# A change to a kernel

A Trainium2 kernel in raw Bass. Each change is traced through the code before it is run; then its result is given, and at the end why.

## The inputs

From the reference program:

~~~python
D_MODEL = 1024
BATCH = 1
SEQ = 256
DEPTH = 1
N_MIXERS = 4
EPS = 1e-6
CONV_WIDTH = 31
HGRN_EXPAND = 128
HGRN_HEADS = D_MODEL // HGRN_EXPAND
HGRN_CHUNK = 64
POOL_WINDOWS = (2, 4, 8, 16)
POOL_GROUPS = len(POOL_WINDOWS)
POOL_DIM = D_MODEL // POOL_GROUPS
SB_HEADS = 16
SB_HEAD_DIM = D_MODEL // SB_HEADS
SB_BLOCK = 128
MOE_GROUPS = 4
MOE_EXPERTS_PER_GROUP = 8
MOE_EXPERTS = MOE_GROUPS * MOE_EXPERTS_PER_GROUP
MOE_TOP_K = 2
MOE_HIDDEN = D_MODEL // 2
MOE_BLOCK = 128
DEPTH_2 = 2
N_A = DEPTH_2 // 2
N_B = DEPTH_2 - N_A
H_A = 16
NOPE_A = 64
ROPE_A = 32
V_A = 64
Q_LORA = 768
KV_LORA = 256
WIDTH_A = H_A * V_A
QBLOCK = 128
H_B = 16
HD_B = 64
WIDTH_B = H_B * HD_B
MOBA_BLOCK = 256
MOBA_TOPK = 3
QCHUNK = 8
THETA = 10000.0
LN_EPS = 1e-5
RMS_EPS = 1e-6
ALPHA = (2 * DEPTH_2) ** 0.25
BETA = (8 * DEPTH_2) ** (-0.25)
_drawn_inputs = setup_inputs
def setup_inputs(seed=0):
    out = dict(first_inputs(seed))
    for name, value in second_inputs(seed + 1).items():
        if name != "x":
            out[name + "_2"] = value
    return out
def setup_inputs(seed=0):
    import zlib
    import numpy as np
    out = dict(_drawn_inputs(seed))
    spreads = {}
    factors = {'ada_b': 3.007,
     'norm_mix_g': 5.403,
     'conv_b_in': 8.0,
     'conv_b_dw': 7.356,
     'conv_ln_g': 4.909,
     'conv_ln_b': 6.692,
     'moe_b_rg': 8.0,
     'moe_b_re': 8.0,
     'mla_q_norm_2': 8.0,
     'mla_kv_norm_2': 8.0}
    for name, (base, spread) in spreads.items():
        noise = np.random.default_rng([zlib.crc32(name.encode()), seed]).standard_normal(out[name].shape)
        drawn = base * np.exp(spread * noise) if base else spread * noise
        out[name] = __import__('jax').numpy.asarray(drawn.astype(out[name].dtype))
    for name, factor in factors.items():
        out[name] = (out[name] * factor).astype(out[name].dtype)
    return out
~~~

## The kernel

This version passes the check below. Parts that the changes do not touch are left out, as marked.

~~~python
from contextlib import ExitStack
import numpy as np
import concourse.bass as bass
from concourse import mybir
ALU = mybir.AluOpType
ACT = mybir.ActivationFunctionType
F32 = mybir.dt.float32
I32 = mybir.dt.int32
AX = mybir.AxisListType
P = 128
T = 256
NT = T // P
D = 1024
KD = D // P
TAPS = 31
EXPERTS = 32
# ... lines 17 to 19 left out
KF = HIDDEN // P
SLOTS_A = 2 * T
WIN = 64
# ... lines 23 to 28 left out
HEADS = 16
NOPE, ROPE = 64, 32
QK = NOPE + ROPE
HD = 64
KQ = 768 // P
KKV = 256 // P
SCALE_A = QK ** -0.5
SCALE_B = HD ** -0.5
SLOT = 4096
RING = 9
RING_C = 7
BODY = 3
LOOPS = EXPERTS // BODY
# ... lines 42 to 47 stand in the diff
R_IOTA2 = P + SLOTS_A
R_COLS = 2 * P + SLOTS_A
A_MASK, A_COS, A_SIN = 0, T, 2 * T
A_COLS = 3 * T
B_COS, B_SIN, B_ROT = 0, T, 2 * T
B_COLS = 2 * T + P
LOT0 = [("ada_b", 48), ("conv_b_in", 16), ("norm_mix_g", 8), ("norm_ffn_g", 8), ("final_g", 8),
# ... lines 55 to 66 left out
def two_blocks(nc, A, out):
    with ExitStack() as ctx:
        def sb(name, shape, dt=F32):
            return ctx.enter_context(nc.sbuf_tensor(name, shape, dt))
        sems = {}
        def sem(name):
            if name not in sems:
                sems[name] = ctx.enter_context(nc.semaphore(name))
            return sems[name]
        R0 = RING * SLOT
        R = R0 + KD * T
# ... lines 78 to 84 left out
        ps = [ctx.enter_context(nc.psum_tensor(f"bank{i}", [P, 512], F32)) for i in range(8)]
# ... lines 86 to 94 left out
        xT = area(R0, KD, T)
# ... lines 96 to 122 left out
        qh = area(RING_C * SLOT, HEADS, T)
        kh = area((RING_C + 1) * SLOT, HEADS, T)
        cq = area(R, KQ + KKV, T)
        gate = area(R + 2048, KD, T)
# ... lines 127 to 129 left out
        raw = area(R + 6144, 4, 2 * T)
        prob = area(R + 8192, 4, 3 * P)
        prob_t = area(R + 9728, 4, 3 * P)
        ac = arena[:, R + 11264:R + 11264 + A_COLS]
# ... lines 134 to 139 left out
        kb = area(RING_C * SLOT + 2048, KD, T)
# ... lines 141 to 145 left out
        def slot(s, k=KD, n=512):
            return arena[:, s * SLOT:s * SLOT + k * n].rearrange("p (k n) -> p k n", k=k)
        use, fills, reads = {}, [0] * 8, [0] * 8
        def plan(name, b, readers=1, counted=1):
            use[name] = (b, fills[b], reads[b], reads[b] + readers)
            fills[b] += counted
            reads[b] += readers
# ... lines 153 to 176 left out
        for j in range(KD):
            plan(("gather", j), j % 4)
        BEFORE_EXPERTS = list(reads)
        for n in range(4):
            plan(("acc", n), 4 + n, readers=2, counted=0)
        plan("ms3", 7)
        for j in range(KQ + KKV):
            plan(("cq", j), j % 4)
# ... lines 185 to 199 stand in the diff
                    for j in range(KD):
                        plan(("raw", n, j), j % 4)
# ... lines 202 to 209 stand in the diff
                if 0 <= i - 2 < HEADS:
                    plan(("pt", layer, i - 2), 2 + i % 2)
                if 0 <= i - 3 and (i - 3) % 2 == 0:
                    plan(("o", layer, (i - 3) // 2), 4 + (i - 3) // 2 % 2)
            for j in range(KD):
                plan(("proj2", layer, j), j % 4)
            plan(("mean2", layer), 6, readers=0)
            plan(("var2", layer), 7)
# ... lines 218 to 220 left out
        def may_fill(pe, name):
            b, _, before, _ = use[name]
            if before:
                pe.wait_ge(sem(f"bank{b}_read"), before)
            return ps[b]
        def filled(eng, name):
            b, n, _, _ = use[name]
            eng.wait_ge(sem(f"bank{b}_full"), n + 1)
            return ps[b]
        def full(name):
            return sem(f"bank{use[name][0]}_full")
        def read(name):
            return sem(f"bank{use[name][0]}_read")
        def moved(eng, name):
            b, _, _, after = use[name]
            eng.wait_ge(sem(f"bank{b}_read"), after)
        def cols(w, lo, n, k=KD):
            return w[:, lo:lo + n].rearrange("(k p) n -> p k n", p=P)
        chunks = []
        def chunk(name, s, parts, last):
            chunks.append((name, s, parts, last))
# ... lines 242 to 245 left out
        for i, (kind, n) in enumerate(order):
# ... lines 247 to 253 left out
            else:
                chunk((kind, n), s, [(slot(s), cols(A["conv_w_out"][0], 512 * n, 512))], ("proj1", 4 * n + 3))
        CHUNKS_A = len(chunks)
        assert CHUNKS_A % RING == 0
        def next_c():
            return (RING_C - 1 + len(chunks) - CHUNKS_A) % RING_C
        mw = A["mla_w_in_2"][0]
        for n in range(2):
            s = next_c()
# ... lines 263 to 274 stand in the diff
        for kind, w in (("kv", A["moba_w_kv_2"]), ("in", A["moba_w_in_2"][0])):
            for n in range(4):
                s = next_c()
# ... lines 278 to 284 stand in the diff
            chunk(("wo", 1, n), s, [(slot(s), cols(A["moba_w_o_2"][0], 512 * n, 512))], ("proj2", 1, 4 * n + 3))
        landed, place, count = {}, {}, [0] * RING
        for i, (name, s, parts, _) in enumerate(chunks):
            if i == CHUNKS_A:
                EXPERT_BASE = list(count)
                for e in range(EXPERTS):
                    for m in range(3):
# ... lines 292 to 294 left out
        def arrived(eng, name):
            eng.wait_ge(sem(f"slot{place[name]}"), landed[name])
            return place[name]
# ... lines 298 to 300 left out
        GU_BANK, Y_BANK, T_BANK = ps[0], ps[1], ps[2]
        ACC = ps[4:8]
# ... lines 303 to 311 left out
        def _(sp):
            sp.dma_start(x_tok, A["x"][0].rearrange("(t p) n -> p t n", p=P)).then_inc(sem("x_in"), 16)
            sp.wait_ge(sem("rows_in"), 16 * (len(LOT0) + len(LOT1) + 2))
            def load(i):
                _, s, parts, _ = chunks[i]
                for dst, src in parts:
                    sp.dma_start(dst, src).then_inc(sem(f"slot{s}"), 16)
# ... lines 319 to 370 left out
        def _(pool):
# ... lines 372 to 374 left out
            for j in range(KD):
                for w in range(PE_TAPS):
                    if made >= DIAGS:
                        pool.wait_ge(sem("diag_used"), made - DIAGS + 1)
                    pool.tensor_scalar(diag[:, made % DIAGS, :], ident, col("dw", w * KD + j), 0.0,
                                       ALU.mult, ALU.add).then_inc(sem("diag_ready"), 1)
# ... lines 381 to 388 left out
            def window(e, r, b, ready):
                place = e if r == 0 else e + (4 + EXPERTS * r)
                ranks = small[:, P * r:P * (r + 1)].rearrange("p (q e) -> p q e", q=2 * NT)
                pool.tensor_copy(own[:, b, :].unsqueeze(2), ranks[:, :, bass.ds(e, 1)]).then_inc(sem("own_ready"), 1)
                pool.wait_ge(sem("own_ready"), e + 1 if r == 0 else e * 3 + (EXPERTS + r))
                at = pool.value_load(table[0:1, bass.ds(place, 1)], min_val=0, max_val=SLOTS_A)
                pool.tensor_copy(xw[b], xg[:, :, bass.ds(at, WIN)])
                for t in range(NT):
                    ins = pool.tensor_scalar(weighted[b][:, t, :], rc[:, R_IOTA2:R_IOTA2 + P], own[:, b, t:t + 1],
                                             own[:, b, NT + t:NT + t + 1], ALU.is_equal, ALU.mult)
                ins.then_inc(ready, 1)
# ... lines 400 to 407 left out
            with pool.If(overflow(pool)):
                pool.wait_ge(sem("combined"), 1)
                with pool.Fori(0, EXPERTS) as e:
                    for r in range(1, 4):
                        pool.wait_ge(sem("over_done"), e * 3 + r)
                        window(e, r, 0, sem("over_window"))
# ... lines 414 to 423 stand in the diff
                b = n % 4
                pool.tensor_scalar(prob[:, b, 0:P], prob[:, b, 0:P], srec[:, b, 0:1], 0.0, ALU.mult, ALU.add)
                pool.tensor_scalar(prob[:, b, P:3 * P], prob[:, b, P:3 * P], srec[:, b, 1:2], 0.0,
                                   ALU.mult, ALU.add).then_inc(sem("probs_ready"), 1)
            for i in range(HEADS):
                scale_probs(i)
# ... lines 430 to 438 left out
        def _(act):
# ... lines 440 to 444 left out
            act.dma_start(consts[:, :], A["k_base"]).then_inc(sem("consts_in"), 16)
            for lot, names in ((0, LOT0), (1, LOT1)):
                at = 0
                for name, n in names:
                    act.dma_start(rows[at:at + n, lot, :], rows_of(name)).then_inc(sem("rows_in"), 16)
# ... lines 450 to 454 left out
            act.dma_start(brow[:, 0:GROUPS], A["moe_b_rg"]).then_inc(sem("router_in"), 16)
            act.dma_start(brow[:, GROUPS:GROUPS + EXPERTS], A["moe_b_re"]).then_inc(sem("router_in"), 16)
            def norm_std(name, n, eps):
                bank = filled(act, name)
                to = std if name in ("ms1", "var1", "ms2") else std2
# ... lines 460 to 527 left out
            for j in range(0, KD, 2):
                bank = filled(act, ("gather", j))
                act.activation(xg[:, j, 0:SLOTS_A], bank[:, :], ACT.Copy).then_inc(read(("gather", j)), 1)
            def silu(full_sem, n, done):
                act.wait_ge(full_sem, n)
                act.activation(silu_g, GU_BANK[WIN:2 * WIN, :], ACT.Silu).then_inc(done, 1)
            def move_turned(full_sem, n, b, done):
                act.wait_ge(full_sem, n)
                act.activation(turned_e[b], T_BANK[:, :], ACT.Copy).then_inc(done, 1)
# ... lines 537 to 551 left out
            act.dma_start(ac, A["k_mla"]).then_inc(sem("mla_in"), 16)
            act.dma_start(wrope, cols(mw, D, ROPE)).then_inc(sem("wrope_in"), 16)
            for j in range(KD):
                moved(act, ("acc", j // 2))
                act.activation(sq2[:, j, :], xT[:, j, :], ACT.Square).then_inc(sem("squared3"), 1)
            norm_std("ms3", D, eps6)
            for j in range(KQ + KKV):
                moved(act, ("cq", j))
                act.activation(sq2[:, j, :], cq[:, j, :], ACT.Square).then_inc(sem("squared5"), 1)
            norm_std("msq", KQ * P, eps6)
            act.wait_ge(sem("rstd_ready"), 5)
# ... lines 563 to 590 stand in the diff
                        act.activation(prob[:, b, 0:P], prob[:, b, 0:P], ACT.Exp, bias=smin[:, b, 0:1],
                                       scale=-1.0, accum_out=ssum[:, b, 0:1]).then_inc(sem("exp_done"), 1)
                        act.activation(prob[:, b, P:3 * P], prob[:, b, P:3 * P], ACT.Exp, bias=smin[:, b, 1:2],
                                       scale=-1.0, accum_out=ssum[:, b, 1:2]).then_inc(sem("exp_done"), 1)
                    if i >= 2:
                        n = i - 2
                        name = ("pt", layer, n)
                        bank = filled(act, name)
                        if n >= 4:
                            filled(act, ("o", layer, (n - 4) // 2))
                        act.activation(prob_t[:, n % 4, :], bank[:, 0:3 * P], ACT.Copy).then_inc(read(name), 1)
            def out_norm(layer):
                for j in range(KD):
                    act.wait_ge(sem("centred2"), KD * layer + j + 1)
                    act.activation(sq2[:, j, :], xT[:, j, :], ACT.Square).then_inc(sem("squared4"), 1)
                norm_std(("var2", layer), D, eps5)
                for j in range(KD):
                    act.wait_ge(sem("normed2"), KD * layer + j + 1)
                    to = final if layer else xT
                    act.activation(to[:, j, :], xT[:, j, :], ACT.Identity, bias=col("ln_b_2", KD * layer + j)) \
                        .then_inc(sem("layer_ready"), 1)
            attention(0)
            out_norm(0)
            act.dma_start(bc, A["k_moba"]).then_inc(sem("moba_in"), 16)
            for n in range(2):
                for j in range(KD):
                    name = ("raw", n, j)
                    bank = filled(act, name)
# ... lines 619 to 626 stand in the diff
                    else:
                        act.activation(v[:, w // 2, (w % 2) * 512:(w % 2 + 1) * 512], bank[:, :], ACT.Copy) \
                            .then_inc(read(name), 1)
            attention(1)
            out_norm(1)
            for t in range(NT):
                name = ("out", t, 1)
                bank = filled(act, name)
                act.activation(out_tok[:, t, 512:D], bank[:, :], ACT.Copy).then_inc(sem(f"out_ready{t}"), 1)
        @block.tensor
        def _(pe):
# ... lines 638 to 640 left out
            for j in range(KD):
                bank = may_fill(pe, ("x", j))
                for t in range(NT):
                    mm = pe.transpose(bank[:, t * P:(t + 1) * P], x_tok[:, t, j * P:(j + 1) * P], ident)
                mm.then_inc(full(("x", j)), 1)
            pe.wait_ge(sem("rows_in"), 16 * (len(LOT0) + len(LOT1) + 2))
            bank = may_fill(pe, "par")
            for lot, n, at in ((0, LOT0_ROWS, 0), (1, LOT1_ROWS, LOT0_ROWS), (2, DW_ROWS, COL["dw"]),
                               (3, DW_ROWS, COL["dw"] + DW_ROWS)):
                mm = pe.transpose(bank[:, at:at + n], rows[0:n, lot, :], ident[0:n, 0:n])
            mm.then_inc(full("par"), 1)
            def total(name, src, tiles, ready):
                bank = may_fill(pe, name)
                for k in range(tiles):
                    ready(k)
                    mm = pe.matmul(bank[:, 0:T], ones, src[:, k, :], start=(k == 0), stop=(k == tiles - 1))
                mm.then_inc(full(name), 1)
            def project(name, w, lo, m, rhs, k0=0, n=T, at=0, part=0, tiles=KD, done=True, ready=None):
                bank = ps[use[name][0]]
                for k in range(tiles):
                    if ready:
                        ready(k)
                    mm = pe.matmul(bank[part:part + m, at:at + n], w[:, k, lo:lo + m], rhs[:, k0 + k, :],
                                   start=(k == 0), stop=(k == tiles - 1))
                if done:
                    mm.then_inc(full(name), 1)
            total("ms1", sq, KD, lambda k: pe.wait_ge(sem("squared0"), k + 1))
            def ada(g):
                pe.wait_ge(sem("c_ready"), 1)
                bank = may_fill(pe, ("ada", g))
                for i in range(4):
                    w = slot(arrived(pe, ("ada", 4 * g + i)))
                    for k in range(KD):
                        for c in range(4):
                            mm = pe.matmul(bank[32 * c:32 * c + 32, i * P:(i + 1) * P], cact[:, k, :],
                                           w[:, k, c * P:(c + 1) * P], start=(k == 0), stop=(k == KD - 1),
                                           skip_group_check=True)
                mm.then_inc(full(("ada", g)), 1)
            def ada_columns(g):
                bank = may_fill(pe, ("mod", g))
                moved(pe, ("ada", g))
                for i in range(4):
                    mm = pe.transpose(bank[:, i * P:(i + 1) * P], ada_rows[:, i * P:(i + 1) * P], ident)
# ... lines 684 to 686 left out
            def glu(j):
                w = slot(arrived(pe, ("glu", j // 2)))
                may_fill(pe, ("glu_a", j))
                project(("glu_a", j), w, (j % 2) * P, P, h,
                        ready=(lambda k: pe.wait_ge(sem("h_ready"), k + 1)) if j == 0 else None)
                may_fill(pe, ("glu_g", j))
                project(("glu_g", j), w, 256 + (j % 2) * P, P, h)
            def convolve(j):
# ... lines 695 to 697 left out
                for w in range(PE_TAPS):
                    made = j * PE_TAPS + w
                    pe.wait_ge(sem("diag_ready"), made + 1)
                    mm = pe.matmul(bank[:, (j % 2) * T:(j % 2 + 1) * T], diag[:, made % DIAGS, :],
# ... lines 702 to 762 left out
            def gate_up(b, wu, wg):
                for k in range(KD):
                    for half, w in ((0, wu), (1, wg)):
                        mm = pe.matmul(GU_BANK[half * WIN:(half + 1) * WIN, :], xw[b][:, k, :], w[:, k, :],
                                       start=(k == 0), stop=(k == KD - 1), skip_group_check=True)
                return mm
            def turn(b):
                for t in range(NT):
                    lo = KF * WIN + t * P
                    pe.transpose(T_BANK[:, lo:lo + P], weighted[b][:, t, :], ident)
                for f in range(KF):
                    mm = pe.transpose(T_BANK[:, f * WIN:(f + 1) * WIN], hid[:, f * P:(f + 1) * P],
                                      ident[0:WIN, 0:WIN])
                return mm
            def down(b, w):
                for f in range(KF):
                    for half in range(2):
                        mm = pe.matmul(Y_BANK[half * WIN:(half + 1) * WIN, :], hid_t[b][:, f, :],
                                       w[:, f, half * 512:(half + 1) * 512], start=(f == 0), stop=(f == KF - 1),
                                       skip_group_check=True)
                return mm
            def combine(b):
                for j in range(4):
                    for half in range(2):
                        rows_ = slice(half * WIN, (half + 1) * WIN)
                        mm = pe.matmul(ACC[2 * half + j // 2][:, (j % 2) * T:(j % 2 + 1) * T],
# ... lines 789 to 822 left out
            with pe.If(overflow(pe)):
                with pe.Fori(0, EXPERTS) as e:
                    pe.wait_ge(sem("over_in"), e * 48 + 48)
                    for r in range(3):
                        n = e * 3 + (r + 1)
                        pe.wait_ge(sem("over_window"), n)
                        gate_up(0, slot(1), slot(0)).then_inc(sem("over_gate_up"), 1)
                        pe.wait_ge(sem("over_hidden"), n)
                        turn(0).then_inc(sem("over_turned"), 1)
                        pe.wait_ge(sem("over_turned_moved"), n)
                        down(0, slot(2, KF, D)).then_inc(sem("over_down"), 1)
# ... lines 834 to 836 left out
            for n in range(2):
                w = slot(arrived(pe, ("cq", n)))
                for j in range(4 * n, 4 * n + 4):
                    may_fill(pe, ("cq", j))
                    project(("cq", j), w, (j % 4) * P, P, xT,
                            ready=(lambda k: pe.wait_ge(sem("x_normed"), k + 1)) if j == 0 else None)
            total("msq", sq2, KQ, lambda k: pe.wait_ge(sem("squared5"), k + 1))
            bank = may_fill(pe, "mskv")
            for k in range(KKV):
                pe.wait_ge(sem("squared5"), KQ + k + 1)
                mm = pe.matmul(bank[:, 0:T], ones, sq2[:, KQ + k, :], start=(k == 0), stop=(k == KKV - 1))
            mm.then_inc(full("mskv"), 1)
# ... lines 849 to 859 stand in the diff
                for n in range(2):
                    name = ("v1", t, n)
                    bank = may_fill(pe, name)
                    for k in range(KKV):
                        pe.wait_ge(sem("latent_ready"), KQ + k + 1)
# ... lines 865 to 883 stand in the diff
                        name = ("s", layer, i)
                        bank = may_fill(pe, name)
                        q, k = q_of(i), k_of(i)
# ... lines 887 to 892 stand in the diff
                        bank = may_fill(pe, name)
                        pe.wait_ge(sem("probs_ready"), HEADS * layer + n + 1)
                        for c in range(3):
                            mm = pe.transpose(bank[:, c * P:(c + 1) * P], prob[:, n % 4, c * P:(c + 1) * P], ident)
                        mm.then_inc(full(name), 1)
                    if i >= 3:
                        n = i - 3
                        name = ("o", layer, n // 2)
                        at = HD * (n % 2)
                        bank = may_fill(pe, name) if n % 2 == 0 else ps[use[name][0]]
                        moved(pe, ("pt", layer, n))
                        pe.matmul(bank[at:at + HD, 0:T], v[:, 0, n * HD:(n + 1) * HD], prob_t[:, n % 4, 0:T],
                                  start=True, stop=False, skip_group_check=True)
                        mm = pe.matmul(bank[at:at + HD, P:T], v[:, 1, n * HD:(n + 1) * HD],
                                       prob_t[:, n % 4, T:3 * P], start=False, stop=True, skip_group_check=True)
                        if n % 2:
                            mm.then_inc(full(name), 1)
            def out_layer(layer):
                for n in range(2):
                    w = slot(arrived(pe, ("wo", layer, n)))
                    for j in range(4 * n, 4 * n + 4):
                        may_fill(pe, ("proj2", layer, j))
                        project(("proj2", layer, j), w, (j % 4) * P, P, o,
                                ready=(lambda k: moved(pe, ("o", layer, k))) if j == 0 else None)
                total(("mean2", layer), xT, KD, lambda k: moved(pe, ("proj2", layer, k)))
                total(("var2", layer), sq2, KD, lambda k: pe.wait_ge(sem("squared4"), KD * layer + k + 1))
# ... lines 919 to 932 stand in the diff
                bank = may_fill(pe, name)
                moved(pe, ("raw", n, j))
                pe.matmul(bank[:, 0:T], bc[:, B_ROT:B_ROT + P], raw_b[:, j, :], start=True, stop=True) \
                    .then_inc(full(name), 1)
            for n, kind in enumerate(("kv", "in")):
                for j in range(KD):
# ... lines 939 to 941 left out
                    project(("raw", n, j), w, (j % 4) * P, P, xT,
                            ready=(lambda k: pe.wait_ge(sem("layer_ready"), k + 1)) if n == j == 0 else None)
# ... lines 944 to 948 left out
                if n == 0:
                    ws = [slot(arrived(pe, (kind, 2))), slot(arrived(pe, (kind, 3)))]
                    for t in range(NT):
                        for half in range(2):
                            name = ("v2", t, half)
                            bank = may_fill(pe, name)
                            for k in range(KD):
                                mm = pe.matmul(bank[:, :], xT[:, k, t * P:(t + 1) * P], ws[half][:, k, :],
# ... lines 957 to 967 stand in the diff
                        for n in range(2):
# ... lines 969 to 975 stand in the diff
                    name = ("out", t, half)
                    bank = may_fill(pe, name)
                    for j in range(4):
                        pe.wait_ge(sem("layer_ready"), KD + 4 * half + j + 1)
                        mm = pe.transpose(bank[:, j * P:(j + 1) * P], final[:, 4 * half + j, t * P:(t + 1) * P], ident)
                    mm.then_inc(full(name), 1)
        @block.vector
        def _(dve):
            steps = [0]
            def then(ins):
                steps[0] += 1
                ins.then_inc(sem("vector_step"), 1)
                dve.wait_ge(sem("vector_step"), steps[0])
# ... lines 989 to 1000 left out
            for j in range(KD):
                bank = filled(dve, ("x", j))
                dve.tensor_copy(xT[:, j, :], bank[:, 0:T]).then_inc(read(("x", j)), 1)
            bank = filled(dve, "par")
            dve.tensor_copy(par[:, :], bank[:, 0:PAR]).then_inc(read("par"), 1)
# ... lines 1006 to 1034 left out
            def tap(pair, first_tap, last_tap):
                bank = ps[use[("conv", pair)][0]]
                for w in range(first_tap, last_tap):
                    for c in range(2):
# ... lines 1039 to 1044 left out
                        done = sem("conv_done") if w == taps - 1 else sem("tap_done")
                        to = bank[:, c * T:(c + 1) * T]
# ... lines 1047 to 1181 left out
            for r in range(1, 4):
                lo = EXPERTS + 4 + EXPERTS * (r - 1)
# ... lines 1184 to 1211 left out
            for j in range(KD):
                bank = ACC[j // 2]
                dve.scalar_tensor_tensor(out=xT[:, j, :], in0=bank[:, (j % 2) * T:(j % 2 + 1) * T],
                                         scalar=mod[:, 40 + j:41 + j], in1=xT[:, j, :],
                                         op0=ALU.mult, op1=ALU.add).then_inc(read(("acc", j // 2)), 1)
            rstd = rstd_of("ms3")
            for j in range(KD):
                moved(dve, ("acc", j // 2))
                dve.scalar_tensor_tensor(out=xT[:, j, :], in0=xT[:, j, :], scalar=col("final_g", j), in1=rstd,
                                         op0=ALU.mult, op1=ALU.mult).then_inc(sem("x_normed"), 1)
            for j in range(KQ + KKV):
                bank = filled(dve, ("cq", j))
                dve.tensor_copy(cq[:, j, :], bank[:, 0:T]).then_inc(read(("cq", j)), 1)
            rq = rstd_of("msq")
            for j in range(KQ):
                moved(dve, ("cq", j))
                dve.scalar_tensor_tensor(out=cq[:, j, :], in0=cq[:, j, :], scalar=col("mla_q_norm_2", j), in1=rq,
                                         op0=ALU.mult, op1=ALU.mult).then_inc(sem("latent_ready"), 1)
            rkv = rstd_of("mskv")
            for j in range(KKV):
                moved(dve, ("cq", KQ + j))
                dve.scalar_tensor_tensor(out=cq[:, KQ + j, :], in0=cq[:, KQ + j, :],
                                         scalar=col("mla_kv_norm_2", j), in1=rkv,
                                         op0=ALU.mult, op1=ALU.mult).then_inc(sem("latent_ready"), 1)
            swap = [(i + ROPE // 2) % ROPE for i in range(ROPE)]
            cosA = ac[NOPE:QK, A_COS:A_COS + T]
            sinA = ac[NOPE:QK, A_SIN:A_SIN + T]
            dve.wait_ge(sem("mla_in"), 16)
            moved(dve, "krope")
            k_raw, k_turn = raw[NOPE:QK, 3, 0:T], raw[NOPE:QK, 3, T:2 * T]
            then(dve.stream_shuffle(k_turn, k_raw, swap))
            then(dve.tensor_tensor(k_turn, k_turn, sinA, ALU.mult))
            then(dve.tensor_tensor(k_raw, k_raw, cosA, ALU.mult))
            dve.tensor_tensor(k_raw, k_raw, k_turn, ALU.add).then_inc(sem("krope_ready"), 1)
            for t in range(NT):
# ... lines 1247 to 1267 stand in the diff
                    if i < HEADS:
                        b = i % 4
                        name = ("s", layer, i)
                        bank = filled(dve, name)
                        if i >= 4:
                            filled(dve, ("pt", layer, i - 4))
                        dve.tensor_tensor_reduce(out=prob[:, b, 0:P], in0=bank[:, 0:P], in1=mask[:, P:T],
                                                 scale=-scale, scalar=3e38, op0=ALU.add, op1=ALU.min,
                                                 accum_out=smin[:, b, 0:1]).then_inc(sem("scores_part"), 1)
                        dve.wait_ge(sem("scores_part"), HEADS * layer + i + 1)
                        dve.tensor_tensor_reduce(out=prob[:, b, P:3 * P], in0=bank[:, P:3 * P], in1=mask,
                                                 scale=-scale, scalar=3e38, op0=ALU.add, op1=ALU.min,
                                                 accum_out=smin[:, b, 1:2]).then_inc(read(name), 1)
                    if 1 <= i <= HEADS:
                        b = (i - 1) % 4
                        dve.wait_ge(sem("exp_done"), 2 * (HEADS * layer + i))
                        dve.reciprocal(srec[:, b, :], ssum[:, b, :]).then_inc(sem("sum_inverse"), 1)
                    if i >= 5 and (i - 5) % 2 == 0 and (i - 5) // 2 < HEADS // 2:
                        merge(layer, (i - 5) // 2)
# ... lines 1287 to 1292 stand in the diff
                    name = ("proj2", layer, j)
                    bank = filled(dve, name)
                    dve.scalar_tensor_tensor(out=xT[:, j, :], in0=xT[:, j, :], scalar=ALPHA, in1=bank[:, 0:T],
                                             op0=ALU.mult, op1=ALU.add).then_inc(read(name), 1)
                name = ("mean2", layer)
                bank = filled(dve, name)
                for j in range(KD):
                    dve.scalar_tensor_tensor(out=xT[:, j, :], in0=bank[:, 0:T], scalar=-1.0 / D, in1=xT[:, j, :],
                                             op0=ALU.mult, op1=ALU.add).then_inc(sem("centred2"), 1)
                dve.wait_ge(sem("centred2"), KD * (layer + 1))
                rs = rstd_of(("var2", layer))
                for j in range(KD):
                    dve.scalar_tensor_tensor(out=xT[:, j, :], in0=xT[:, j, :], scalar=col("ln_g_2", KD * layer + j),
                                             in1=rs, op0=ALU.mult, op1=ALU.mult).then_inc(sem("normed2"), 1)
# ... lines 1307 to 1309 left out
            for n in range(2):
                for j in range(KD):
                    name = ("rot", n, j)
                    bank = filled(dve, name)
                    dve.tensor_tensor(turned[:, j, :], bank[:, 0:T], bc[:, B_SIN:B_SIN + T], ALU.mult) \
                        .then_inc(read(name), 1)
                    moved(dve, name)
                    dve.wait_ge(sem("raw_cos"), KD * n + j + 1)
                    to = qb if n else kb
# ... lines 1319 to 1331 left out
def shape_constants():
# ... lines 1333 to 1337 left out
    mask = np.concatenate([np.zeros((P, P)), np.where(i[None, :] <= i[:, None], 0.0, -BIG)], 1)
    def tables(dim):
        inv = np.float32(10000.0) ** (-np.arange(0, dim, 2, dtype=np.float32) / np.float32(dim))
        ang = np.arange(T, dtype=np.float32)[None, :] * inv.astype(np.float32)[:, None]
        ang = np.concatenate([ang, ang], 0)
        return np.cos(ang), np.sin(ang)
    cos, sin = tables(ROPE)
# ... lines 1345 to 1352 stand in the diff
        if m % HD < HD // 2:
            rot[m + HD // 2, m] = -1.0
        else:
            rot[m - HD // 2, m] = 1.0
    moba = np.concatenate([np.tile(cos, (2, 1)), np.tile(sin, (2, 1)), rot], 1)
    return {"k_base": base, "k_route": route, "k_mla": mla, "k_moba": moba}
def kernel(**inputs):
# ... lines 1360 to 1362 left out
    arrays, A = {}, {}
# ... lines 1364 to 1366 left out
    for name, a in given.items():
        arrays[f"in_{name}"] = a
        A[name] = nc.dram_tensor(f"in_{name}", a.shape, mybir.dt.from_np(a.dtype), kind="ExternalInput").ap()
# ... lines 1370 to 1373 left out
~~~

## The check

Each version is built for the chip and then run in the instruction-level simulator with its race detector on. The run must end, and the outputs must be finite and agree with the reference within bounds. A version can fail by a data race, a semaphore race, a deadlock, NaN or inf, wrong values, a read of memory that it has not written, or a refusal by the build. The simulator fills memory that was never written with NaN and refuses most reads of bytes that still belong to an earlier tile.

## Change 1, to the kernel above

~~~diff
--- before.py
+++ after.py
@@ -42,6 +42,7 @@
 PEELED = EXPERTS - LOOPS * BODY
 PE_TAPS = 7
 DIAGS = 8
+GATES_AT = 13
 C_IDENT, C_ONES = 0, P
 R_STRICT, R_IOTA = 0, P
 R_IOTA32 = R_IOTA
@@ -185,15 +186,16 @@
         plan("msq", 7)
         plan("mskv", 6)
         plan("krope", 4)
-        for j in range(KD):
-            plan(("gate1", j), j % 4)
+        for j in range(KD // 2):
+            plan(("gate", 0, j), j % 4)
         for t in range(NT):
             for n in range(2):
                 plan(("v1", t, n), 2 * t + n)
-        for p in range(HEADS // 2):
-            plan(("kn", p), p % 4)
-        for p in range(HEADS // 2):
-            plan(("q", p), p % 4)
+        for g in range(HEADS // 4):
+            plan(("kn", g), g % 4, readers=2)
+        for g in range(HEADS // 4):
+            plan(("qn", g), g % 2, readers=2)
+            plan(("qr", g), 2 + g % 2)
         for layer in (0, 1):
             if layer:
                 for n in range(2):
@@ -202,8 +204,10 @@
                         if j:
                             plan(("rot", n, j - 1), 4 + (j - 1) % 2)
                     plan(("rot", n, KD - 1), 4 + (KD - 1) % 2)
-                    for w in range(KD if n else 4):
-                        plan(("gate2", w) if n else ("v2", w // 2, w % 2), w % 4)
+                    for w in range(4):
+                        plan(("gate", 1, w) if n else ("v2", w // 2, w % 2), w % 4)
+            for half in range(2):
+                plan(("gates", layer, half), 6 + half)
             for i in range(HEADS + 3):
                 if i < HEADS:
                     plan(("s", layer, i), i % 2)
@@ -263,12 +267,13 @@
             chunk(("cq", n), s, [(slot(s), cols(mw, 512 * n, 512))], ("cq", 4 * n + 3))
         for n in range(2):
             s = next_c()
-            chunk(("gate1", n), s, [(slot(s), cols(mw, D + ROPE + 512 * n, 512))], ("gate1", 4 * n + 3))
+            chunk(("gate", 0, n), s, [(slot(s), cols(mw, D + ROPE + 512 * n, 512))],
+                  ("gates", 0, 1) if n else ("gate", 0, 3))
         s = next_c()
-        chunk("ukv", s, [(slot(s, KKV, 2048), cols(A["mla_w_ukv_2"][0], 0, 2048))], ("kn", HEADS // 2 - 1))
+        chunk("ukv", s, [(slot(s, KKV, 2048), cols(A["mla_w_ukv_2"][0], 0, 2048))], ("kn", HEADS // 4 - 1))
         for n in range(4):
             s = next_c()
-            chunk(("uq", n), s, [(slot(s, KQ, 384), cols(A["mla_w_uq_2"][0], 384 * n, 384))], ("q", 2 * n + 1))
+            chunk(("uq", n), s, [(slot(s, KQ, 384), cols(A["mla_w_uq_2"][0], 384 * n, 384))], ("qr", n))
         for n in range(2):
             s = next_c()
             chunk(("wo", 0, n), s, [(slot(s), cols(A["mla_w_o_2"][0], 512 * n, 512))], ("proj2", 0, 4 * n + 3))
@@ -278,7 +283,7 @@
                 if n < 2:
                     last = ("raw", int(kind == "in"), 4 * n + 3)
                 else:
-                    last = ("v2", 1, n - 2) if kind == "kv" else ("gate2", 4 * n - 5)
+                    last = ("v2", 1, n - 2) if kind == "kv" else ("gate", 1, 3) if n == 2 else ("gates", 1, 1)
                 chunk((kind, n), s, [(slot(s), cols(w, 512 * n, 512))], last)
         for n in range(2):
             s = next_c()
@@ -414,10 +419,10 @@
             pool.wait_ge(sem("krope_ready"), 1)
             src = raw[NOPE:QK, 3, 0:T].unsqueeze(1).broadcast_to((ROPE, HEADS, T))
             pool.tensor_copy(kh[NOPE:QK, :, :], src).then_inc(sem("krope_spread"), 1)
-            cosA = ac[NOPE:QK, A_COS:A_COS + T].unsqueeze(1).broadcast_to((ROPE, 2, T))
-            for p in range(HEADS // 2):
-                pool.wait_ge(sem("q_shuffled"), p + 1)
-                pool.tensor_tensor(qh[NOPE:QK, 2 * p:2 * p + 2, :], qh[NOPE:QK, 2 * p:2 * p + 2, :], cosA,
+            pool.wait_ge(sem("krope_spread"), 1)
+            for g in range(HEADS // 4):
+                pool.wait_ge(sem("q_shuffled"), g + 1)
+                pool.tensor_tensor(raw[:, g % 2, 0:T], raw[:, g % 2, 0:T], ac[:, A_COS:A_COS + T],
                                    ALU.mult).then_inc(sem("q_cos"), 1)
             def scale_probs(n):
                 pool.wait_ge(sem("sum_inverse"), n + 1)
@@ -563,28 +568,37 @@
             norm_std("mskv", KKV * P, eps6)
             bank = filled(act, "krope")
             act.activation(raw[NOPE:QK, 3, 0:T], bank[NOPE:QK, 0:T], ACT.Copy).then_inc(read("krope"), 1)
-            for j in range(KD):
-                name = ("gate1", j)
+            for j in range(KD // 2):
+                name = ("gate", 0, j)
                 bank = filled(act, name)
                 act.activation(gate[:, j, :], bank[:, 0:T], ACT.Silu).then_inc(read(name), 1)
             for t in range(NT):
                 name = ("v1", t, 0)
                 bank = filled(act, name)
                 act.activation(v[:, t, 0:512], bank[:, :], ACT.Copy).then_inc(read(name), 1)
-            for p in range(HEADS // 2):
-                if p % 2:
-                    continue
-                name = ("kn", p)
+            for g in range(HEADS // 4):
+                name = ("kn", g)
                 bank = filled(act, name)
-                act.activation(kh[0:NOPE, 2 * p:2 * p + 2, :], bank[0:NOPE, :].rearrange("p (h n) -> p h n", h=2),
+                act.activation(kh[0:NOPE, 4 * g:4 * g + 4:2, :], bank[0:NOPE, :].rearrange("p (h n) -> p h n", h=2),
                                ACT.Copy).then_inc(read(name), 1)
-            for p in range(HEADS // 2):
-                name = ("q", p)
+            for g in range(HEADS // 4):
+                name = ("qn", g)
                 bank = filled(act, name)
-                act.activation(qh[0:QK, 2 * p:2 * p + 2, :], bank[0:QK, :].rearrange("p (h n) -> p h n", h=2),
+                act.activation(qh[0:NOPE, 4 * g:4 * g + 4:2, :], bank[0:NOPE, :].rearrange("p (h n) -> p h n", h=2),
                                ACT.Copy).then_inc(read(name), 1)
+                name = ("qr", g)
+                bank = filled(act, name)
+                if g >= 2:
+                    act.wait_ge(sem("q_ready"), g - 1)
+                act.activation(raw[:, g % 2, 0:T], bank[:, 0:T], ACT.Copy).then_inc(read(name), 1)
             def attention(layer):
                 for i in range(HEADS + 2):
+                    if i == GATES_AT:
+                        for half in range(2):
+                            name = ("gates", layer, half)
+                            bank = filled(act, name)
+                            to = gate[:, 4 + 2 * half:6 + 2 * half, :].rearrange("p j n -> p (j n)")
+                            act.activation(to, bank[:, :], ACT.Silu).then_inc(read(name), 1)
                     if i < HEADS:
                         b = i % 4
                         moved(act, ("s", layer, i))
@@ -619,8 +633,8 @@
                     if n:
                         act.wait_ge(sem("turned"), j + 1)
                     act.activation(raw_b[:, j, :], bank[:, 0:T], ACT.Copy).then_inc(read(name), 1)
-                for w in range(KD if n else 4):
-                    name = ("gate2", w) if n else ("v2", w // 2, w % 2)
+                for w in range(4):
+                    name = ("gate", 1, w) if n else ("v2", w // 2, w % 2)
                     bank = filled(act, name)
                     if n:
                         act.activation(gate[:, w, :], bank[:, 0:T], ACT.Silu).then_inc(read(name), 1)
@@ -849,11 +863,10 @@
             pe.wait_ge(sem("wrope_in"), 16)
             may_fill(pe, "krope")
             project("krope", wrope, 0, ROPE, xT, part=NOPE)
-            for n in range(2):
-                w = slot(arrived(pe, ("gate1", n)))
-                for j in range(4 * n, 4 * n + 4):
-                    may_fill(pe, ("gate1", j))
-                    project(("gate1", j), w, (j % 4) * P, P, xT)
+            w = slot(arrived(pe, ("gate", 0, 0)))
+            for j in range(4):
+                may_fill(pe, ("gate", 0, j))
+                project(("gate", 0, j), w, j * P, P, xT)
             w = slot(arrived(pe, "ukv"), KKV, 2048)
             wv = w.rearrange("p k (h c) -> p k h c", c=P)
             for t in range(NT):
@@ -865,19 +878,37 @@
                         mm = pe.matmul(bank[:, :].rearrange("p (h c) -> p h c", c=HD), cq[:, KQ + k, t * P:(t + 1) * P], wv[:, k, 8 * n:8 * n + 8, NOPE:P],
                                        start=(k == 0), stop=(k == KKV - 1))
                     mm.then_inc(full(name), 1)
-            for p in range(HEADS // 2):
-                name = ("kn", p)
-                may_fill(pe, name)
-                for half in range(2):
-                    project(name, w, (2 * p + half) * P, NOPE, cq, k0=KQ, at=half * T, tiles=KKV, done=half == 1)
-            for n in range(4):
-                w = slot(arrived(pe, ("uq", n)), KQ, 384)
-                for p in (2 * n, 2 * n + 1):
-                    name = ("q", p)
-                    may_fill(pe, name)
-                    for half in range(2):
-                        project(name, w, ((2 * p + half) % 4) * QK, QK, cq, at=half * T, tiles=KQ, done=half == 1)
-            def attention(layer, q_of, k_of, ready):
+            def pairs(name, w, heads, lo, rhs, k0, tiles):
+                bank = may_fill(pe, name)
+                for c in range(2):
+                    for k in range(tiles):
+                        for half in range(2):
+                            mm = pe.matmul(bank[half * NOPE:(half + 1) * NOPE, c * T:(c + 1) * T],
+                                           w[:, k, heads + 2 * c + half, lo:lo + NOPE], rhs[:, k0 + k, :],
+                                           start=(k == 0), stop=(k == tiles - 1), skip_group_check=True)
+                mm.then_inc(full(name), 1)
+            for g in range(HEADS // 4):
+                pairs(("kn", g), wv, 4 * g, 0, cq, KQ, KKV)
+            for g in range(HEADS // 4):
+                w = slot(arrived(pe, ("uq", g)), KQ, 384).rearrange("p k (h c) -> p k h c", c=QK)
+                pairs(("qn", g), w, 0, 0, cq, 0, KQ)
+                name = ("qr", g)
+                bank = may_fill(pe, name)
+                for k in range(KQ):
+                    for c in range(4):
+                        mm = pe.matmul(bank[ROPE * c:ROPE * (c + 1), 0:T], w[:, k, c, NOPE:QK], cq[:, k, :],
+                                       start=(k == 0), stop=(k == KQ - 1), skip_group_check=True)
+                mm.then_inc(full(name), 1)
+            def more_gates(layer, w, i):
+                tile = i // 3
+                name = ("gates", layer, tile // 2)
+                bank = may_fill(pe, name) if i % 6 == 0 else ps[use[name][0]]
+                for k in range(3 * (i % 3), min(3 * (i % 3) + 3, KD)):
+                    mm = pe.matmul(bank[:, (tile % 2) * T:(tile % 2 + 1) * T], w[:, k, tile * P:(tile + 1) * P],
+                                   xT[:, k, :], start=(k == 0), stop=(k == KD - 1), skip_group_check=True)
+                if i % 6 == 5:
+                    mm.then_inc(full(name), 1)
+            def attention(layer, q_of, k_of, ready, w):
                 for i in range(HEADS + 3):
                     if i < HEADS:
                         ready(i)
@@ -887,6 +918,8 @@
                         pe.matmul(bank[:, 0:P], q[:, 0:P], k[:, 0:P], start=True, stop=True)
                         pe.matmul(bank[:, P:3 * P], q[:, P:T], k[:, 0:T], start=True, stop=True) \
                             .then_inc(full(name), 1)
+                    if i < 12:
+                        more_gates(layer, w, i)
                     if 0 <= i - 2 < HEADS:
                         n = i - 2
                         name = ("pt", layer, n)
@@ -919,14 +952,16 @@
             def ready_a(i):
                 if i == 0:
                     pe.wait_ge(sem("krope_spread"), 1)
-                    for p in range(HEADS // 2 - 4, HEADS // 2):
-                        moved(pe, ("kn", p))
+                    for g in range(HEADS // 4):
+                        moved(pe, ("kn", g))
                     pe.wait_ge(sem("mla_in"), 16)
                     for t in range(NT):
                         for n in range(2):
                             moved(pe, ("v1", t, n))
-                pe.wait_ge(sem("q_ready"), i // 2 + 1)
-            attention(0, lambda i: qh[0:QK, i, :], lambda i: kh[0:QK, i, :], ready_a)
+                moved(pe, ("qn", i // 4))
+                pe.wait_ge(sem("q_ready"), i // 4 + 1)
+            attention(0, lambda i: qh[0:QK, i, :], lambda i: kh[0:QK, i, :], ready_a,
+                      slot(arrived(pe, ("gate", 0, 1))))
             out_layer(0)
             def rotate(n, j):
                 name = ("rot", n, j)
@@ -957,11 +992,10 @@
                                                start=(k == 0), stop=(k == KD - 1))
                             mm.then_inc(full(name), 1)
                 else:
-                    for j in range(KD):
-                        if j % 4 == 0:
-                            w = slot(arrived(pe, (kind, 2 + j // 4)))
-                        may_fill(pe, ("gate2", j))
-                        project(("gate2", j), w, (j % 4) * P, P, xT)
+                    w = slot(arrived(pe, (kind, 2)))
+                    for j in range(4):
+                        may_fill(pe, ("gate", 1, j))
+                        project(("gate", 1, j), w, j * P, P, xT)
             def ready_b(i):
                 if i == 0:
                     for t in range(NT):
@@ -969,7 +1003,8 @@
                             moved(pe, ("v2", t, n))
                 pe.wait_ge(sem("turned"), KD + i // 2 + 1)
             attention(1, lambda i: qb[HD * (i % 2):HD * (i % 2) + HD, i // 2, :],
-                      lambda i: kb[HD * (i % 2):HD * (i % 2) + HD, i // 2, :], ready_b)
+                      lambda i: kb[HD * (i % 2):HD * (i % 2) + HD, i // 2, :], ready_b,
+                      slot(arrived(pe, ("in", 3))))
             out_layer(1)
             for t in range(NT):
                 for half in range(2):
@@ -1247,21 +1282,26 @@
                 name = ("v1", t, 1)
                 bank = filled(dve, name)
                 dve.tensor_copy(v[:, t, 512:D], bank[:, :]).then_inc(read(name), 1)
-            for p in range(1, HEADS // 2, 2):
-                name = ("kn", p)
+            for g in range(HEADS // 4):
+                name = ("kn", g)
                 bank = filled(dve, name)
-                dve.tensor_copy(kh[0:NOPE, 2 * p:2 * p + 2, :], bank[0:NOPE, :].rearrange("p (h n) -> p h n", h=2)) \
-                    .then_inc(read(name), 1)
-            sin2 = sinA.unsqueeze(1).broadcast_to((ROPE, 2, T))
-            for p in range(HEADS // 2):
-                moved(dve, ("q", p))
-                turn = raw[NOPE:QK, p % 2, :].rearrange("p (h n) -> p h n", h=2)
-                q = qh[NOPE:QK, 2 * p:2 * p + 2, :]
+                dve.tensor_copy(kh[0:NOPE, 4 * g + 1:4 * g + 4:2, :],
+                                bank[NOPE:2 * NOPE, :].rearrange("p (h n) -> p h n", h=2)).then_inc(read(name), 1)
+            for g in range(HEADS // 4):
+                name = ("qn", g)
+                bank = filled(dve, name)
+                dve.tensor_copy(qh[0:NOPE, 4 * g + 1:4 * g + 4:2, :],
+                                bank[NOPE:2 * NOPE, :].rearrange("p (h n) -> p h n", h=2)).then_inc(read(name), 1)
+                moved(dve, ("qr", g))
+                q, turn = raw[:, g % 2, 0:T], raw[:, g % 2, T:2 * T]
                 dve.stream_shuffle(turn, q, swap).then_inc(sem("q_shuffled"), 1)
-                dve.wait_ge(sem("q_shuffled"), p + 1)
-                then(dve.tensor_tensor(turn, turn, sin2, ALU.mult))
-                dve.wait_ge(sem("q_cos"), p + 1)
-                dve.tensor_tensor(q, q, turn, ALU.add).then_inc(sem("q_ready"), 1)
+                dve.wait_ge(sem("q_shuffled"), g + 1)
+                then(dve.tensor_tensor(turn, turn, ac[:, A_SIN:A_SIN + T], ALU.mult))
+                dve.wait_ge(sem("q_cos"), g + 1)
+                for c in range(4):
+                    part = slice(ROPE * c, ROPE * (c + 1))
+                    ins = dve.tensor_tensor(qh[NOPE:QK, 4 * g + c, :], q[part], turn[part], ALU.add)
+                ins.then_inc(sem("q_ready"), 1)
             mask = ac[:, A_MASK:A_MASK + T]
             def attention(layer, scale):
                 for i in range(HEADS + 4):
@@ -1287,6 +1327,7 @@
             def merge(layer, p):
                 name = ("o", layer, p)
                 bank = filled(dve, name)
+                moved(dve, ("gate", layer, p) if p < 4 else ("gates", layer, (p - 4) // 2))
                 dve.tensor_tensor(o[:, p, :], bank[:, 0:T], gate[:, p, :], ALU.mult).then_inc(read(name), 1)
             def out_norm(layer):
                 for j in range(KD):
@@ -1345,8 +1386,8 @@
     sign = np.where(np.arange(ROPE) < ROPE // 2, -1.0, 1.0)[:, None]
     mla = np.zeros((P, A_COLS))
     mla[:, 0:T] = mask
-    mla[NOPE:QK, A_COS:A_COS + T] = cos
-    mla[NOPE:QK, A_SIN:A_SIN + T] = sin * sign
+    mla[:, A_COS:A_COS + T] = np.tile(cos, (P // ROPE, 1))
+    mla[:, A_SIN:A_SIN + T] = np.tile(sin * sign, (P // ROPE, 1))
     cos, sin = tables(HD)
     rot = np.zeros((P, P))
     for m in range(P):
~~~

### Trace

1. Hunks in order.
- `GATES_AT = 13`.
- Plans: `gate` on banks 0–3; `kn` on banks 0–3 and `qn` on 0/1, two readers each; `qr` on 2/3; `gates` on 6/7.
- Chunks: new `last` names.
- Pool: waits `krope_spread`, multiplies `raw[:, g % 2, 0:T]` by cos.
- ACT: four gates, even heads of `kh`/`qh`, `qr` into `raw`, late Silu into `gate[:, 4:8]`.
- PE: `pairs`, `qr`, `more_gates`, `ready_a`.
- DVE: odd heads, rope on 128 partitions, a wait in `merge`.
- Constants: cos/sin tiled to 128 rows.

2. Do two readers confuse a `bank_read` count? With N the bank 0 count after `v1`: `kn` 0 ends at N+2, `qn` 0 at N+4, `qn` 2 at N+6. ACT and DVE each add 1 per fill. Each printed wait (`may_fill`, `moved`) names a `before` or `after` value, never N+1, N+3 or N+5. The next pair of increments needs `full`, which follows `may_fill` at the even value. So N+2 is met only by both `kn` 0 reads. PE issues gate, v1, kn 0–3, then qn/qr alternately, matching the plan.

3. Do ACT and DVE collide in one bank? ACT reads `bank[0:NOPE, :]`, quadrants 0–1. DVE reads `bank[NOPE:2 * NOPE, :]`, quadrants 2–3, with nothing ordering the two. The Trainium skill, "PSUM — Partial Sum Buffer", states that two engines collide on the same bank and quadrant, even read against read, and that different quadrants of one bank ran clean. These footprints share no quadrant. Both follow `filled`, and PE refills only after both increments.

4. Accumulation groups. The same page says a start clears bits over the bank on the quadrants written.
- `pairs`, c=0: half 0 starts on partitions 0–63, half 1 on 64–127, which are independent. c=1 starts after c=0 has ended and clears bits only.
- `qr`: four groups at partitions 0, 32, 64, 96, one per quadrant, as column tiles on disjoint partitions.
- `more_gates`: i=0,1,2 cover k 0–2, 3–5, 6–7 of tile 0 in bank 6, columns 0:256. i=3–5 fill columns 256:512, `full` at i=5. i=6–11 repeat in bank 7, `full` at 11. The interleaved s, pt and o matmuls write banks 0–5, so the open group keeps its bits.

5. Values. `bank[half, c]` holds head `heads + 2c + half`. For g=1, ACT writes `kh[.., 4:8:2]`, heads 4 and 6; DVE writes `5:8:2`, heads 5 and 7. For g=3 these are 12, 14 and 13, 15. The `uq` chunk g has 384 = 4×96 columns with local heads 0–3. `qr` quadrant c is the rope part of head 4g+c, added into `qh[NOPE:QK, 4 * g + c, :]`. The 32-entry `swap` acts per group of 32 partitions, and the tables are tiled with period 32. Rows 64:96 keep their old contents for `cosA` and `sinA`. The late weights `("gate", 0, 1)` and `("in", 3)` hold tiles 4–7, and half h lands in `gate[:, 4+2h:6+2h]`. All agree.

6. Operands. Pool touches SBUF only. Each DVE add has both inputs at partition 32c, the same quadrant, which satisfies the rule in the Trainium skill, "VectorE: DVE Perf Modes"; its model tracks output and input start quadrants separately. The 64→0 copy has one PSUM input and quadrant-aligned starts. Whether the builder limits such a shift, the Trainium skill does not say. Every changed matmul output is 256 fp32 columns within a bank.

7. The `raw` double buffer.
- g=0: ACT writes `raw[:, 0, 0:T]`; DVE passes `moved(dve, ("qr", 0))` and shuffles into `turn`. Pool waits `q_shuffled` ≥ 1 before its in-place multiply. DVE's sin multiply completes through `then`, and the adds wait `q_cos` ≥ 1.
- g=2 reuses slot 0: ACT waits `q_ready` ≥ 1, raised by the fourth add of g=0. The DVE queue is strict FIFO, and all four adds had passed the `q_cos` wait. The shuffle's overwrite of `turn` follows `moved` on `qr` 2, hence that same increment.
- g=3 waits `q_ready` ≥ 2 for slot 1.
Every byte of q and `turn` is written before it is read. Pool's read of `ac` follows `krope_ready`, behind `dve.wait_ge(sem("mla_in"), 16)`. The spread reads slot 3, apart from slots 0/1. Earlier tenants of the `raw` area are in lines left out.

8. PE's reads of `qh` and `kh`. At i=0 `moved` covers all four `kn`, both readers. At i=5, `moved(pe, ("qn", 1))` and `q_ready` ≥ 2; at i=15, `qn` 3 and ≥ 4. The removed `q` waits are all replaced. `s` 0 waits for the `qn` 2 reads, `s` 1 for `qn` 3, and `pt` for the `qr` reads.

9. Banks 6 and 7. `gates` 0 waits the `mskv`/`msq` read counts; the increments inside `norm_std` are left out. `mean2` and `var2` now wait for the Silu reads via `may_fill`. `mean2` has `readers=0`, so is `("gates", 1, 0)` ordered after DVE's read of bank 6? The chain is `dve.wait_ge(sem("centred2"), …)`, then `normed2`, then ACT's `layer_ready`, then PE's wait at the first `raw` projection. That chain precedes `attention(1)`.

10. `xT` is now read during attention. DVE overwrites it after `filled(dve, ("proj2", …))`. Those matmuls come after `more_gates`, and matmuls complete in program order, so the reads are finished.

11. Ring of 7 slots, `(6 + index) % 7`: cq 6, 0; gate 1, 2; ukv 3; uq 4, 5, 6, 0; wo 1, 2; kv 3–6; in 0–3; wo 4, 5. Slot 2's next tenant, `("wo", 0, 1)`, is released by `("gates", 0, 1)` at i=11 and is needed only in `out_layer(0)`. All `uq` chunks load before it. `("in", 3)` follows kv 0, done early, and has no successor. `("qr", n)` is issued after `qn` n, so it covers both uses. The SP wait itself is left out; the names give no cycle.

12. Deadlock at the late gates? DVE calls `merge(p=4)` at i=13, waiting for ACT's Silu at the top of ACT's i=13. ACT gets there after i=12, which needs `s` 12 moved (DVE i=12), `pt` 10 (PE i=12, through `sum_inverse` 11 at DVE i=11) and `o` 3 full. PE's `o` 4 needs merge 2, at DVE i=9. `gates` were full at PE i=5 and 11. None of these needs DVE's merge at 13. p=5 uses half 0; p=6 and 7 use half 1. In the rope loop, ACT's g=2 wait needs only DVE's g=0, which needs only `qn` 0 and `qr` 0.

13. Weighing. No printed line yields a missing wait, an ambiguous count, a cycle or a wrong index. The riskiest new access is the simultaneous ACT and DVE read of the `kn`/`qn` banks. It is closed by the split `bank[0:NOPE, :]` against `bank[NOPE:2 * NOPE, :]` and by `readers=2`. A detector working by whole bank would report a race there; the partition-shifting DVE operands are the second risk. The version is expected to pass.

Verdict before the run: it passes the check (chance of passing: 73 in 100).

### Result

The version passed the check.

## Why change 1 passed

A near version failed with a data race:

~~~text
RaceCondition: Serialization hazard (Pool instruction with Q7 core 0 reading SBUF partitions 64-79 then Pool instruction with Q7 core 4 reading SBUF partitions 64-79): the earlier instruction is Pool instruction #192 and engine Pool is only synchronized with Pool instructions through #191 when the current instruction issues; two Q7 cores both reading, or both writing, the same 16 SBUF partitions at the same time can corrupt data and hang the Pool engine (seen on trn2 hardware). Make the Pool engine wait for the earlier instruction's completion before it issues the current one.
Earlier instruction:
[cut]
~~~

From that version to this one:

~~~diff
--- before.py
+++ after.py
@@ -420,4 +420,5 @@
             src = raw[NOPE:QK, 3, 0:T].unsqueeze(1).broadcast_to((ROPE, HEADS, T))
             pool.tensor_copy(kh[NOPE:QK, :, :], src).then_inc(sem("krope_spread"), 1)
+            pool.wait_ge(sem("krope_spread"), 1)
             for g in range(HEADS // 4):
                 pool.wait_ge(sem("q_shuffled"), g + 1)
~~~

The weak place was on Pool. The spread `pool.tensor_copy(kh[NOPE:QK, :, :], src)` reads `raw[NOPE:QK, 3, 0:T]`, partitions 64–95. The next Pool instruction now multiplies `raw[:, g % 2, 0:T]` over all 128 partitions. `pool.wait_ge(sem("krope_spread"), 1)` holds it until the copy completes. The `q_shuffled` wait cannot do that: DVE raises it without waiting for the spread.

Without that line the run reports Q7 core 0, then core 4, reading partitions 64–79, with Pool synchronized only through #191, so not with #192. The earlier instruction is cut; likely #192 is the spread and the later one is the g=0 multiply.

The rule comes from the message: two Q7 cores must not both read, or both write, the same 16 partitions at once. It goes by partitions, so slot 3 against slots 0/1 does not help.

The Trainium skill, "GPSIMD Engine Reference", agrees that consecutive Pool instructions are no barrier between cores.

The kernel before the change had no such wait. Its multiply covered `qh[NOPE:QK, …]`, the copy's own partitions, so likely the same cores served both. On a chip: not run.

The trace in hindsight. The trace passed the version without testing the line the near run proves necessary. Step 1 lists the `krope_spread` wait; step 7 clears the spread by slot ("apart from slots 0/1"), while the hazard goes by partition. Steps 2, 3, 7 and 12 carried the rest.

Step 12 is false in "needs only `qn` 0 and `qr` 0": DVE's g=0 also waits `q_cos` ≥ 1 from Pool, behind `krope_spread` ≥ 1. No cycle follows.

The result settles, for the check alone, both doubts of step 13: the quadrant-split PSUM reads and the partition-shifting DVE operands are accepted. Steps 7, 9 and 11 rested partly on left-out lines (`raw`'s earlier tenants, `norm_std`'s increments, the SP wait).

To carry over. When a change alters the partition range of a Pool instruction, compare it with the Pool instruction before it. If the ranges that both read, or both write, overlap but start at different partitions, look for a wait that covers the earlier one's completion, or an explicit drain, even when the two touch different bytes.
